# A change to a kernel

A Trainium2 kernel in Tile for eight cores. Each change is traced through the code before it is run; then its result is given, and at the end why.

## The reference

~~~python
import jax, jax.numpy as jnp
from jax import lax
import numpy as np
D_MODEL = 1024
BATCH = 1
SEQ = 256
DEPTH = 2
HEAD_DIM = 64
N_GROUPS_A = 4
N_HEADS_B = 6
N_HEADS_C = 6
W_A = N_GROUPS_A * HEAD_DIM
W_B = N_HEADS_B * HEAD_DIM
W_C = N_HEADS_C * HEAD_DIM
D_MIX = W_A + W_B + W_C
OFF_B = W_A
OFF_C = W_A + 2 * W_B
D_IN_PROJ = W_A + 2 * W_B + 3 * W_C
CHUNK = 128
CONV_WIDTH = 3
D_FF_DENSE = 2816
N_EXPERTS = 8
TOP_K = 2
D_FF_EXPERT = 3584
N_DENSE = (DEPTH + 1) // 2
N_MOE = DEPTH // 2
EPS = 1e-6
kernel_name = "hybrid_fourier_gmlp_shortconv_moe_encoder"
def rmsnorm(x, g):
    x32 = x.astype(jnp.float32)
    y = x32 * lax.rsqrt(jnp.mean(x32 * x32, axis=-1, keepdims=True) + EPS)
    return (y * g.astype(jnp.float32)).astype(x.dtype)
def layernorm(x, g, b):
    x32 = x.astype(jnp.float32)
    mu = jnp.mean(x32, axis=-1, keepdims=True)
    xc = x32 - mu
    y = xc * lax.rsqrt(jnp.mean(xc * xc, axis=-1, keepdims=True) + EPS)
    return (y * g.astype(jnp.float32) + b.astype(jnp.float32)).astype(x.dtype)
def depthwise_conv_centred(x, w):
    c = x.shape[-1]
    return lax.conv_general_dilated(
        x, w[:, None, :].astype(x.dtype), window_strides=(1,),
        padding=((CONV_WIDTH // 2, CONV_WIDTH // 2),),
        dimension_numbers=('NWC', 'WIO', 'NWC'), feature_group_count=c)
def hybrid_mixer(h, w_in, vg, vb, ws, bs, cw, w_out):
    bn, s, _ = h.shape
    p = h @ w_in
    a = p[..., :W_A].reshape(bn, s, N_GROUPS_A, HEAD_DIM).astype(jnp.float32)
    a = jnp.fft.fftn(a, axes=(1, 3), norm='ortho').real
    a = a.reshape(bn, s, W_A).astype(h.dtype)
    uv = jax.nn.gelu(p[..., OFF_B:OFF_C])
    u, v = uv[..., :W_B], uv[..., W_B:]
    v = layernorm(v, vg, vb).reshape(bn, s // CHUNK, CHUNK, N_HEADS_B, HEAD_DIM)
    z = jnp.einsum('hpq,bcqhd->bcphd', ws, v) + bs[None, None, :, :, None]
    g = u * z.reshape(bn, s, W_B)
    pc = p[..., OFF_C:]
    b_gate, c_gate, xc = pc[..., :W_C], pc[..., W_C:2 * W_C], pc[..., 2 * W_C:]
    y = b_gate * depthwise_conv_centred(c_gate * xc, cw)
    return jnp.concatenate([a, g, y], axis=-1) @ w_out
def swiglu(h, wg, wu, wd):
    return (jax.nn.silu(h @ wg) * (h @ wu)) @ wd
def moe_swiglu(h, router_w, wg, wu, wd):
    logits = (h @ router_w).astype(jnp.float32)
    top_v, top_i = lax.top_k(logits, TOP_K)
    gates = jax.nn.softmax(top_v, axis=-1)
    combine = jnp.sum(jax.nn.one_hot(top_i, N_EXPERTS, dtype=jnp.float32) * gates[..., None], axis=-2)
    combine = combine.astype(h.dtype)
    out = jnp.zeros_like(h)
    for e in range(N_EXPERTS):
        out = out + combine[..., e:e + 1] * swiglu(h, wg[e], wu[e], wd[e])
    return out
def setup_float32(seed: int = 0) -> dict:
    key = jax.random.key(0)
    ks = jax.random.split(key, 20)
    f32 = jnp.float32
    nrm = lambda k, shape, scale: jax.random.normal(k, shape, f32) * scale
    return {
        'x': nrm(ks[0], (BATCH, SEQ, D_MODEL), 1.0),
        'norm_mix_g': 1.0 + nrm(ks[1], (DEPTH, D_MODEL), 0.01),
        'w_in': nrm(ks[2], (DEPTH, D_MODEL, D_IN_PROJ), D_MODEL ** -0.5),
        'vnorm_g': 1.0 + nrm(ks[3], (DEPTH, W_B), 0.01),
        'vnorm_b': nrm(ks[4], (DEPTH, W_B), 0.01),
        'w_spatial': nrm(ks[5], (DEPTH, N_HEADS_B, CHUNK, CHUNK), CHUNK ** -0.5),
        'b_spatial': 1.0 + nrm(ks[6], (DEPTH, CHUNK, N_HEADS_B), 0.01),
        'conv_w': nrm(ks[7], (DEPTH, CONV_WIDTH, W_C), CONV_WIDTH ** -0.5),
        'w_out': nrm(ks[8], (DEPTH, D_MIX, D_MODEL), D_MIX ** -0.5),
        'norm_ffn_g': 1.0 + nrm(ks[9], (DEPTH, D_MODEL), 0.01),
        'dense_w_gate': nrm(ks[10], (N_DENSE, D_MODEL, D_FF_DENSE), D_MODEL ** -0.5),
        'dense_w_up': nrm(ks[11], (N_DENSE, D_MODEL, D_FF_DENSE), D_MODEL ** -0.5),
        'dense_w_down': nrm(ks[12], (N_DENSE, D_FF_DENSE, D_MODEL), D_FF_DENSE ** -0.5),
        'router_w': nrm(ks[13], (N_MOE, D_MODEL, N_EXPERTS), D_MODEL ** -0.5),
        'moe_w_gate': nrm(ks[14], (N_MOE, N_EXPERTS, D_MODEL, D_FF_EXPERT), D_MODEL ** -0.5),
        'moe_w_up': nrm(ks[15], (N_MOE, N_EXPERTS, D_MODEL, D_FF_EXPERT), D_MODEL ** -0.5),
        'moe_w_down': nrm(ks[16], (N_MOE, N_EXPERTS, D_FF_EXPERT, D_MODEL), D_FF_EXPERT ** -0.5),
        'norm_final_g': 1.0 + nrm(ks[17], (D_MODEL,), 0.01),
    }
def reference_float32(x, norm_mix_g, w_in, vnorm_g, vnorm_b, w_spatial, b_spatial, conv_w, w_out,
              norm_ffn_g, dense_w_gate, dense_w_up, dense_w_down, router_w,
              moe_w_gate, moe_w_up, moe_w_down, norm_final_g):
    h = x
    for i in range(DEPTH):
        hn = rmsnorm(h, norm_mix_g[i])
        h = h + hybrid_mixer(hn, w_in[i], vnorm_g[i], vnorm_b[i], w_spatial[i],
                             b_spatial[i], conv_w[i], w_out[i])
        hn = rmsnorm(h, norm_ffn_g[i])
        j = i // 2
        if i % 2 == 0:
            h = h + swiglu(hn, dense_w_gate[j], dense_w_up[j], dense_w_down[j])
        else:
            h = h + moe_swiglu(hn, router_w[j], moe_w_gate[j], moe_w_up[j], moe_w_down[j])
    return rmsnorm(h, norm_final_g)
_drawn_inputs = setup_float32
def setup_float32(seed=0):
    import zlib
    import numpy as np
    out = dict(_drawn_inputs(seed))
    spreads = {}
    factors = {'vnorm_g': 22.732,
     'vnorm_b': 27.407,
     'b_spatial': 18.722,
     'norm_final_g': 32.866,
     'norm_mix_g': 2.68,
     'norm_ffn_g': 8.0}
    for name, (base, spread) in spreads.items():
        noise = np.random.default_rng([zlib.crc32(name.encode()), seed]).standard_normal(out[name].shape)
        drawn = base * np.exp(spread * noise) if base else spread * noise
        out[name] = __import__('jax').numpy.asarray(drawn.astype(out[name].dtype))
    for name, factor in factors.items():
        out[name] = (out[name] * factor).astype(out[name].dtype)
    return out
def setup_inputs():
    return {k: jnp.asarray(v).astype(jnp.bfloat16) for k, v in setup_float32(0).items()}
def reference(**inputs):
    out = reference_float32(**{k: v.astype(jnp.float32) for k, v in inputs.items()})
    return jax.tree.map(lambda v: v.astype(jnp.bfloat16), out)
~~~

## The kernel

This version passes the check below. Parts that the changes do not touch are left out, as marked.

~~~python
import ml_dtypes
import numpy as np
import concourse.bass as bass
import concourse.tile as tile
from concourse import mybir
BF = mybir.dt.bfloat16
HF = mybir.dt.float16
F32 = mybir.dt.float32
I32 = mybir.dt.int32
U32 = mybir.dt.uint32
AF = mybir.ActivationFunctionType
OP = mybir.AluOpType
AX = mybir.AxisListType
ALL = [list(range(8))]
EPS = 1e-6
FEED = {"L0stg": 5.0, "L0yT": 4.0, "f0": 9.0, "drecv": 3.0, "m1": 3.0, "L1stg": 5.0, "L1yT": 5.0}
# ... lines 17 to 38 left out
def kernel(tc, ins, outs):
    nc = tc.nc
    V, S, G, T = nc.vector, nc.scalar, nc.gpsimd, nc.tensor
# ... lines 42 to 44 left out
    SP = nc.sync
# ... lines 46 to 52 left out
    with ExitStack() as es:
        kp = es.enter_context(tc.sbuf_pool(name="kp", bufs=1))
        wp = es.enter_context(tc.sbuf_pool(name="wp", bufs=8))
        rp = es.enter_context(tc.sbuf_pool(name="rp", bufs=2))
        ap_ = es.enter_context(tc.sbuf_pool(name="ap", bufs=9))
        def act(name, shape, dt):
            n = int(np.prod(shape[1:])) * (4 if dt == F32 else 2)
            t_ = ap_.tile([128, 1168], F32, name=name, tag="act")
            v_ = t_[:, 0 : n // 4]
            if dt != F32:
                v_ = v_.bitcast(dt)
            if len(shape) == 3:
                v_ = v_.rearrange("p (a b) -> p a b", a=shape[1])
            if len(shape) == 4:
                v_ = v_.rearrange("p (a b c) -> p a b c", a=shape[1], b=shape[2])
            return v_
        pp = es.enter_context(tc.psum_pool(name="pp", bufs=1))
# ... lines 70 to 79 stand in the diff
        S.dma_start(out=gmix0[:], in_=ins["norm_mix_g"][0].rearrange("(k p) -> p k", p=128), allow_slow_non_contiguous=True)
        SP.dma_start(out=xt[:, 0], in_=xsrc[:, 0])
        S.dma_start(out=xt[:, 1], in_=xsrc[:, 1])
        win = [mp.tile([128, 8, 304], BF, name="win") for l in range(2)]
        def load_win(l, engs):
            src = ins["w_in"][l].rearrange("(k p) f -> p k f", p=128)
            fs = []
            for k in range(8):
                fs.append((0.341, lambda e, k=k: e.dma_start(
                    out=win[l][:, k, 0:240].rearrange("p (j f) -> p j f", j=5),
                    in_=src[:, k, 256:2176].rearrange("p (j f) -> p j f", j=5)[:, :, bass.ds(c48, 48)],
                )))
            fs.append((0.73, lambda e: e.dma_start(out=win[l][:, :, 240:304], in_=src[:, :, bass.ds((pid // 2) * 64, 64)])))
            return fs
        def load_mix_consts(l):
            o = {}
            ws = mp.tile([128, 3, 128], BF, name=f"ws{l}")
            bs = mp.tile([128, 6], BF, name=f"bs{l}")
            vg = mp.tile([128, 48], BF, name=f"vg{l}")
            vb = mp.tile([128, 48], BF, name=f"vb{l}")
            cw = mp.tile([128, 3, 48], BF, name=f"cw{l}")
            wo = mp.tile([128, 8, 128], BF, name=f"wo{l}")
            wsrc = ins["w_out"][l]
            fs = [
                (0.15, lambda e: e.dma_start(out=cw[:], in_=ins["conv_w"][l, :, bass.ds(c48, 48)].partition_broadcast(128))),
                (0.07, lambda e: e.dma_start(out=vg[:], in_=ins["vnorm_g"][l, bass.ds(c48, 48)].partition_broadcast(128))),
                (0.07, lambda e: e.dma_start(out=vb[:], in_=ins["vnorm_b"][l, bass.ds(c48, 48)].partition_broadcast(128))),
                (0.06, lambda e: e.dma_start(out=bs[:], in_=ins["b_spatial"][l])),
            ]
            for i in range(3):
                fs.append((0.18, lambda e, i=i: e.dma_start(out=ws[:, i, :], in_=ins["w_spatial"][l, bass.ds((pid * 3 + i) // 4, 1)].squeeze(0))))
            fs.append((0.2, lambda e: e.dma_start(out=wo[0:48], in_=wsrc[640:1024].rearrange("(s r) n -> r s n", s=8))))
            fs.append((0.2, lambda e: e.dma_start(out=wo[48:96], in_=wsrc[256:640].rearrange("(s r) n -> r s n", s=8))))
            fs.append((0.2, lambda e: e.dma_start(out=wo[96:128], in_=wsrc[0:256].rearrange("(s r) n -> r s n", s=8))))
# ... lines 114 to 120 stand in the diff
        mc = []
        m0, fs = load_mix_consts(0)
        mc.append(m0)
        for i, (_, f) in enumerate(fs[:1]):
            f(SP)
        SP.dma_start(out=cs, in_=cs_d[:, :].rearrange("p (t f) -> p t f", t=2))
        SP.dma_start(out=cdo[:], in_=cd_d[:, :].rearrange("p (a b) -> p a b", a=2)[:, :, bass.ds((pid % 2) * 32, 32)])
        for i, (_, f) in enumerate(fs[1:]):
            f(SP)
        xo = mp.tile([128, 2, 128], BF, name="xo")
        SP.dma_start(out=xo[:], in_=xsrc[:, :, bass.ds(c128, 128)])
        gown, gob = {}, {}
        for nm, l in (("norm_ffn_g", 0), ("norm_mix_g", 1), ("norm_ffn_g", 1)):
            t_ = mp.tile([128, 1], BF, name=f"go_{nm}{l}")
            SP.dma_start(out=t_[:], in_=ins[nm][l, bass.ds(c128, 128)].unsqueeze(1), allow_slow_non_contiguous=True)
            gob[nm, l] = t_
        queue = []
        wgu = wp.tile([128, 8, 896], BF, name="wb", tag="wb")
        dg = wgu[:].rearrange("p k f -> p (k f)")[:, 0 : 8 * 704].rearrange("p (k f) -> p k f", k=8)
        for j, nm in enumerate(("dense_w_gate", "dense_w_up")):
            for h in range(2):
                queue.append((1.09, lambda e, j=j, h=h, nm=nm: e.dma_start(out=dg[:, 4 * h : 4 * h + 4, 352 * j : 352 * j + 352], in_=ins[nm][0].rearrange("(k p) f -> p k f", p=128)[:, 4 * h : 4 * h + 4])))
        wdt = wp.tile([128, 8, 896], BF, name="wb", tag="wb")
        dd = wdt[:].rearrange("p k f -> p (k f)")[:, 0 : 3 * 1024].rearrange("p (k f) -> p k f", k=3)
        queue.append((1.59, lambda e: e.dma_start(out=dd[:, 0:2], in_=ins["dense_w_down"][0, 0:256].rearrange("(k p) f -> p k f", p=128))))
        queue.append((0.57, lambda e: e.dma_start(out=dd[0:96, 2], in_=ins["dense_w_down"][0, 256:352])))
        queue += load_win(1, None)
        m1, fs = load_mix_consts(1)
        mc.append(m1)
        queue += fs
        rw = kp.tile([128, 8], BF, name="rw")
        queue.append((0.06, lambda e: e.dma_start(out=rw[:], in_=ins["router_w"][0])))
        grow = kp.tile([128, 128], BF, name="grow")
        queue.append((0.1, lambda e: e.dma_start(out=grow[:], in_=ins["norm_ffn_g"][1, bass.ds(c128, 128)].partition_broadcast(128))))
        gfin = kp.tile([128, 128], BF, name="gfin")
        queue.append((0.1, lambda e: e.dma_start(out=gfin[:], in_=ins["norm_final_g"][bass.ds(c128, 128)].partition_broadcast(128))))
        moe = [[None] * 3 for e in range(4)]
        def load_moe(eng, e, j, h):
            if h == 0:
                w = wp.tile([128, 8, 896], BF, name="wb", tag="wb")
# ... lines 161 to 168 left out
        for e in range(4):
            for j in range(3):
                for h in range(4):
                    queue.append((1.39 if j < 2 or h == 0 else 1.59 if h < 3 else 0.8, lambda eng, e=e, j=j, h=h: load_moe(eng, e, j, h)))
        def feed(after, us):
            first = True
            while queue and us > 0:
                c, f = queue.pop(0)
                d = f(SP)
                if first:
# ... lines 179 to 213 stand in the diff
            ms = kp.tile([128, 2], F32, name=name + "m")
            V.tensor_scalar(out=ms[:], in0=ssq, scalar1=1.0 / 1024, scalar2=EPS, op0=OP.mult, op1=OP.add)
# ... lines 216 to 340 stand in the diff
        def add_res(acc, name, pool=None):
            h = (pool or mp).tile([128, 256], F32, name=name)
            V.tensor_tensor(out=h[:], in0=acc, in1=hres[:], op=OP.add)
            return h
        def squares(h, name):
            sq = kp.tile([128, 256], BF, name="sq")
            S.activation(sq[:], h[:], AF.Square)
            o = pb[6][:, 0:2]
# ... lines 349 to 374 stand in the diff
            p = pb[f]
# ... lines 376 to 381 stand in the diff
            S.activation(sg[0:n], gs[0:n], AF.Silu)
            us = mp.tile([128, 256], F32, name="us")
            V.tensor_tensor(out=us[0:n], in0=p[0:n, 256:512], in1=rbc[0:n], op=OP.mult)
            V.tensor_tensor(out=hid[0:n, f, :], in0=us[0:n], in1=sg[0:n], op=OP.mult)
        dsend = act("dsend", [128, 8, 256], HF)
        for d in range(8):
            p = pb[3 + d // 2][:, 256 * (d % 2) : 256 * (d % 2) + 256]
            for f in range(3):
# ... lines 390 to 402 stand in the diff
        ep = es.enter_context(tc.sbuf_pool(name="ep", bufs=1, reuse_waits="tile"))
        ysb = ep.tile([128, 8, 768], BF, name="ysb")
        G.memset(ysb[:], 0.0)
        rwg = kp.tile([128, 8], F32, name="rwg")
        V.tensor_scalar(out=rwg[:], in0=rw[:], scalar1=gown["norm_ffn_g", 1][:, 0:1], scalar2=None, op0=OP.mult)
        hown = kp.tile([128, 2, 128], F32, name="hown")
        pay = kp.tile([128, 146], F32, name="paym")
        for t in range(2):
            T.transpose(pb[0][:, 128 * t : 128 * t + 128], hres[:, 128 * t : 128 * t + 128], idf)
        for t in range(2):
            T.matmul(pb[1][:, 8 * t : 8 * t + 8], lhsT=hres[:, 128 * t : 128 * t + 128], rhs=rwg[:], start=True, stop=True)
# ... lines 414 to 421 stand in the diff
        L = kp.tile([128, 2, 8], F32, name="Lg")
        mx = kp.tile([128, 2, 8], F32, name="mx")
        mi = kp.tile([128, 2, 8], U32, name="mi")
        mif = kp.tile([128, 2, 2], F32, name="mif")
        oh = kp.tile([128, 2, 2, 8], F32, name="oh")
        mask = kp.tile([128, 2, 8], BF, name="mask")
        for t in range(2):
            V.tensor_scalar(out=L[:, t], in0=rsum[:, 8 * t : 8 * t + 8], scalar1=r[:, t : t + 1], scalar2=None, op0=OP.mult)
            V.max(out=mx[:, t], in_=L[:, t])
            V.max_index(out=mi[:, t], in_max=mx[:, t], in_values=L[:, t])
        V.tensor_copy(mif[:], mi[:, :, 0:2])
        for t in range(2):
            for j in range(2):
                V.tensor_scalar(out=oh[:, t, j], in0=iota[:, 0:8], scalar1=mif[:, t, j : j + 1], scalar2=None, op0=OP.is_equal)
        V.tensor_tensor(out=mask[:], in0=oh[:, :, 0], in1=oh[:, :, 1], op=OP.add)
        pc = pb[2]
        T.matmul(pc[:, 0:8], lhsT=tri, rhs=mask[:, 0], start=True, stop=True)
        T.matmul(pc[:, 8:16], lhsT=tri, rhs=mask[:, 1], start=True, stop=False)
        T.matmul(pc[:, 8:16], lhsT=ones[:], rhs=mask[:, 0], start=False, stop=True)
        for t in range(2):
            T.matmul(pc[:, 16:24], lhsT=ones[:], rhs=mask[:, t], start=(t == 0), stop=(t == 1))
# ... lines 443 to 448 left out
        for e in range(1, 4):
            V.tensor_tensor(out=off[:, :, e : e + 1], in0=off[:, :, e - 1 : e], in1=cv[:, :, e - 1 : e], op=OP.add)
        pos = kp.tile([128, 2, 8], F32, name="pos")
        V.tensor_tensor(out=pos[:], in0=pc[:, 0:16].rearrange("p (t e) -> p t e", t=2), in1=off[:].rearrange("p g e -> p (g e)").unsqueeze(1).to_broadcast([128, 2, 8]), op=OP.add)
        pm = kp.tile([128, 2, 2, 8], F32, name="pm")
        for t in range(2):
            V.tensor_tensor(out=pm[:, t], in0=oh[:, t], in1=pos[:, t].unsqueeze(1).to_broadcast([128, 2, 8]), op=OP.mult)
        slot = kp.tile([128, 2, 2], F32, name="slot")
        V.tensor_reduce(out=slot[:], in_=pm[:], axis=AX.X, op=OP.add)
        own = kp.tile([1, 8], I32, name="own")
        V.tensor_scalar(out=own[0:1, 0:4], in0=cnt[0:1, bass.ds(vg4, 4)], scalar1=1.0, scalar2=None, op0=OP.max)
        ofo = kp.tile([1, 8], F32, name="ofo")
        V.tensor_copy(ofo[:], off[0:1].rearrange("p g e -> p (g e)"))
        V.tensor_scalar(out=ofo[0:1, 4:8], in0=ofo[0:1, 4:8], scalar1=-512.0, scalar2=None, op0=OP.add)
        V.tensor_copy(own[0:1, 4:8], ofo[0:1, bass.ds(vg4, 4)])
        pe1 = kp.tile([128, 2, 8], F32, name="pe1")
        V.scalar_tensor_tensor(out=pe1[:], in0=pc[:, 0:16].rearrange("p (t e) -> p t e", t=2), scalar=1.0, in1=mask[:], op0=OP.add, op1=OP.mult)
        pown = kp.tile([128, 2, 4], F32, name="pown")
        V.tensor_scalar(out=pown[:], in0=pe1[:, :, bass.ds(vg4, 4)], scalar1=-1.0, scalar2=None, op0=OP.add)
        sel = act("sel", [128, 2, 4, 256], BF)
        for e in range(4):
            for t in range(2):
                V.tensor_scalar(out=sel[:, t, e], in0=iota[:, 0:256], scalar1=pown[:, t, e : e + 1], scalar2=r[:, t : t + 1], op0=OP.is_equal, op1=OP.mult)
        ET = mybir.EngineType
        def vloads(eng, lo, hi):
            return nc.values_load_multi_w_load_instructions(own[0:1, lo : lo + 4], engines=[eng], min_val=0, max_val=hi, skip_runtime_bounds_check_because="counts of 256 tokens")[1]
        tn = vloads(ET.PE, 0, 256)
        vn_ = vloads(ET.DVE, 0, 256)
        sn_ = vloads(ET.Activation, 0, 256)
        vo = vloads(ET.DVE, 4, 512)
        so = vloads(ET.Activation, 4, 512)
        sr = [T.shape_register(e) for e in range(4)]
        vr = [V.shape_register(e) for e in range(4)]
        ar = [S.shape_register(e) for e in range(4)]
# ... lines 483 to 490 stand in the diff
                p = pb[(4 * e + k // 2) % 6]
                o = p[:, 256 * (k % 2) : 256 * (k % 2) + 256].shape_from_register(sr[e])
                for t in range(2):
                    T.matmul(o, lhsT=hg2[:, k, 64 * t : 64 * t + 64].bitcast(HF), rhs=sel[:, t, e, :].shape_from_register(sr[e]), start=(t == 0), stop=(t == 1))
                if k % 4 == 1:
                    V.tensor_copy(xgs[e][:, k - 1 : k + 1, :].shape_from_register(vr[e]), p[:].rearrange("p (a b) -> p a b", a=2).shape_from_register(vr[e]))
                elif k % 4 == 3:
                    S.activation(xgs[e][:, k - 1 : k + 1, :].shape_from_register(ar[e]), p[:].rearrange("p (a b) -> p a b", a=2).shape_from_register(ar[e]), AF.Copy)
        th = kp.tile([128, 2], F32, name="th")
        dif = kp.tile([128, 2], F32, name="dif")
        V.tensor_tensor(out=dif[:], in0=mx[:, :, 0], in1=mx[:, :, 1], op=OP.subtract)
        S.activation(th[:], dif[:], AF.Tanh, scale=0.5)
        gate = kp.tile([128, 2, 2], F32, name="gate")
        V.tensor_scalar(out=gate[:, :, 0], in0=th[:], scalar1=0.5, scalar2=0.5, op0=OP.mult, op1=OP.add)
        V.tensor_scalar(out=gate[:, :, 1], in0=th[:], scalar1=-0.5, scalar2=0.5, op0=OP.mult, op1=OP.add)
        selg = act("selg", [128, 2, 1024], HF)
        PT = act("PT", [128, 8, 256], HF)
        for t in range(2):
            s1 = ep.tile([128, 1024], HF, name="sg1")
            s2 = ep.tile([128, 1024], HF, name="sg2")
            V.tensor_scalar(out=s1[:], in0=iota[:], scalar1=slot[:, t, 0:1], scalar2=gate[:, t, 0:1], op0=OP.is_equal, op1=OP.mult)
            V.tensor_scalar(out=s2[:], in0=iota[:], scalar1=slot[:, t, 1:2], scalar2=gate[:, t, 1:2], op0=OP.is_equal, op1=OP.mult)
            G.tensor_tensor(out=selg[:, t], in0=s1[:], in1=s2[:], op=OP.add)
        bank = 0
        for e in range(4):
            wg, wu, wd = moe[e]
            hd = ep.tile([128, 7, 256], BF, name="hd", bufs=2)
            rx = [xgs[e][:, k, :].shape_from_register(sr[e]) for k in range(8)]
            for f in range(7):
                p = pb[bank % 6]
                bank += 1
                for q, w in ((0, wg), (1, wu)):
                    o = p[:, 256 * q : 256 * q + 256].shape_from_register(sr[e])
                    for k in range(8):
                        T.matmul(o, lhsT=w[:, k, 128 * f : 128 * f + 128], rhs=rx[k], start=(k == 0), stop=(k == 7))
                sg = ep.tile([128, 256], F32, name="sg", bufs=3)
                S.activation(sg[:], p[:, 0:256], AF.Silu)
                V.tensor_tensor(out=hd[:, f, :], in0=p[:, 256:512], in1=sg[:], op=OP.mult)
            for d in range(8):
                p = pb[6 + (d // 2) % 2]
                q = d % 2
                o = p[:, 256 * q : 256 * q + 256].shape_from_register(sr[e])
                for f in range(7):
                    T.matmul(o, lhsT=wd[:, f, 128 * d : 128 * d + 128], rhs=hd[:, f, :].shape_from_register(sr[e]), start=(f == 0), stop=(f == 6))
                if q:
                    pv = p[:].rearrange("p (a b) -> p a b", a=2)
                    if (d // 2) % 2:
                        S.activation(ysb[:, d - 1 : d + 1, bass.ds(so[e], 256)], pv, AF.Copy)
                    else:
                        V.tensor_copy(ysb[:, d - 1 : d + 1, bass.ds(vo[e], 256)], pv)
            if e == 1:
                for gq in range(8):
                    pt = pb[bank % 6][:].bitcast(HF)
                    bank += 1
                    for t in range(2):
                        T.transpose(pt[:, 128 * t : 128 * t + 128], selg[:, t, 128 * gq : 128 * gq + 128], ident)
                    V.tensor_copy(PT[:, gq, :], pt[:, 0:256])
        yrh = [alltoall(f"yr{h}", ysb[:, :, 256 * h : 256 * h + 256], 256) for h in range(2)]
        ysum = ep.tile([128, 8, 128], HF, name="ysum")
        for gq in range(8):
            g_, q = gq // 4, gq % 4
            p = pb[gq // 4][:, 128 * q : 128 * q + 128]
            for s in range(4):
                T.matmul(p, lhsT=yrh[q // 2][:, 4 * g_ + s, 128 * (q % 2) : 128 * (q % 2) + 128], rhs=ident, start=(s == 0), stop=(s == 3))
            if q == 3:
                eng_out = ysum[:, 4 * g_ : 4 * g_ + 4, :].rearrange("p a b -> p (a b)")
                if g_:
                    S.activation(eng_out, pb[1][:], AF.Copy)
                else:
                    V.tensor_copy(eng_out, pb[0][:])
        for t in range(2):
            for gq in range(8):
                T.matmul(pb[2][:, 128 * t : 128 * t + 128], lhsT=PT[:, gq, 128 * t : 128 * t + 128], rhs=ysum[:, gq, :], start=(gq == 0), stop=(gq == 7))
        hf = kp.tile([128, 256], F32, name="hf")
        V.tensor_tensor(out=hf[:], in0=pb[2][:, 0:256], in1=hown[:].rearrange("p a b -> p (a b)"), op=OP.add)
        payf = kp.tile([128, 130], F32, name="payf")
        V.tensor_tensor(out=payf[:, 0:128].bitcast(BF).rearrange("p (a b) -> p a b", a=2), in0=hf[:].rearrange("p (a b) -> p a b", a=2), in1=gfin[:].unsqueeze(1).to_broadcast([128, 2, 128]), op=OP.mult)
        jf = kp.tile([128, 256], BF, name="jf")
        for t in range(2):
            S.activation(jf[:, 128 * t : 128 * t + 128], hf[:, 128 * t : 128 * t + 128], AF.Square, accum_out=payf[:, 128 + t : 129 + t])
        ha = allgather("ha", payf[:], [130], F32)
        ssf = kp.tile([128, 2], F32, name="ssf")
        V.tensor_reduce(out=ssf[:], in_=ha[:, :, 128:130].rearrange("p s c -> p c s"), axis=AX.X, op=OP.add)
        rf = rms_r(ssf[:], "fin")
        hv = ha[:, :, 0:128].bitcast(BF).rearrange("p s (t d) -> p t s d", t=2)
        ot = act("ot", [128, 2, 1024], BF)
        ov = ot.rearrange("p t (s d) -> p t s d", s=8)
        S.activation(ov[:, 1, 0:5], hv[:, 1, 0:5], AF.Copy, scale=rf[:, 1:2])
        V.tensor_scalar(out=ov[:, 0], in0=hv[:, 0], scalar1=rf[:, 0:1], scalar2=None, op0=OP.mult)
        V.tensor_scalar(out=ov[:, 1, 5:8], in0=hv[:, 1, 5:8], scalar1=rf[:, 1:2], scalar2=None, op0=OP.mult)
        for t in range(2):
            SP.dma_start(out=outs[0][0, 128 * t : 128 * t + 128, :], in_=ot[:, t])
~~~

## The check

Each version is built for the chip and then run in the instruction-level simulator with its race detector on. The run must end, and the outputs must be finite and agree with the reference within bounds. A version can fail by a data race, a semaphore race, a deadlock, NaN or inf, wrong values, a read of memory that it has not written, or a refusal by the build. The simulator fills memory that was never written with NaN and refuses most reads of bytes that still belong to an earlier tile. Tile gives a tile its slot at its first write; tiles of one tag take their slots in the order in which the code first writes them, while other ready work may be reordered; a deadlock over slots is found when the kernel is built.

## Change 1, to the kernel above

~~~diff
--- before.py
+++ after.py
@@ -70,10 +70,34 @@
         es2 = ExitStack()
         mp = es2.enter_context(tc.sbuf_pool(name="mp", bufs=1))
         pb = [pp.tile([128, 512], F32, name=f"pb{i}") for i in range(8)]
+        order = tc.manual_schedule()
+        es.enter_context(order)
+        dcol = kp.tile([128, 128], F32, name="dcol")
+        G.iota(dcol[:], pattern=[[1, 128]], base=0, channel_multiplier=-1, allow_small_or_imprecise_dtypes=True)
+        iota = kp.tile([128, 1024], HF, name="iota")
+        G.iota(iota[:], pattern=[[1, 1024]], base=0, channel_multiplier=0, allow_small_or_imprecise_dtypes=True)
+        wsrc_t = kp.tile([128, 512], BF, name="warm")
+        V.memset(wsrc_t[:], 1.0)
+        ones = kp.tile([128, 128], BF, name="ones")
+        V.memset(ones[:], 1.0)
+        onef = kp.tile([128, 128], F32, name="onef")
+        V.memset(onef[:], 1.0)
+        mhalf = kp.tile([128, 2], F32, name="mhalf")
+        V.memset(mhalf[:], -0.5)
+        dummy = kp.tile([128, 8], F32, name="dummy")
+        V.memset(dummy[:], 0.0)
+        def band(name, dt, val, op=OP.is_equal):
+            t_ = kp.tile([128, 128], dt, name=name)
+            V.tensor_scalar(out=t_[:], in0=dcol[:], scalar1=float(val), scalar2=None, op0=op)
+            return t_[:]
+        def warm(n, bank):
+            for _ in range(n):
+                T.matmul(pb[bank][:], lhsT=ones[:], rhs=wsrc_t[:], start=True, stop=True)
+        def table(fn):
+            S.activation(dummy[:, 4:5], dummy[:, 0:1], fn)
+        identb = band("identb", BF, 0)
         for i in range(8):
             V.memset(pb[i][:], 0.0)
-        order = tc.manual_schedule(engines={mybir.EngineType.SP, mybir.EngineType.Pool})
-        es.enter_context(order)
         xt = act("xt", [128, 2, 1024], BF)
         xsrc = ins["x"][0].rearrange("(t p) d -> p t d", p=128)
         gmix0 = mp.tile([128, 8], BF, name="gmix0")
@@ -114,7 +138,8 @@
             o.update(ws=ws, bs=bs, vg=vg, vb=vb, cw=cw, wo=wo)
             return o, fs
         for i, (_, f) in enumerate(load_win(0, None)):
-            f(S if i % 2 else SP)
+            f(S if i in (1, 3) else SP)
+        table(AF.Gelu_apprx_tanh)
         cs_t = mp.tile([128, 2, 512], HF, name="cs")
         cs = cs_t[:]
         cdo = mp.tile([64, 2, 32], HF, name="cdo")
@@ -179,35 +204,20 @@
                     tc.add_manual_dep(d.ins, after.ins.name, mybir.DependencyInfo(mybir.DependencyClass.Sync, mybir.DependencyReason.DATA), reason="loads follow the exchange")
                 first = False
                 us -= c
-        ones = kp.tile([128, 128], BF, name="ones")
-        V.memset(ones[:], 1.0)
-        onef = kp.tile([128, 128], F32, name="onef")
-        V.memset(onef[:], 1.0)
-        mhalf = kp.tile([128, 2], F32, name="mhalf")
-        V.memset(mhalf[:], -0.5)
-        dcol = kp.tile([128, 128], F32, name="dcol")
-        G.iota(dcol[:], pattern=[[1, 128]], base=0, channel_multiplier=-1, allow_small_or_imprecise_dtypes=True)
-        iota = kp.tile([128, 1024], HF, name="iota")
-        G.iota(iota[:], pattern=[[1, 1024]], base=0, channel_multiplier=0, allow_small_or_imprecise_dtypes=True)
-        def band(name, dt, val, op=OP.is_equal):
-            t_ = kp.tile([128, 128], dt, name=name)
-            V.tensor_scalar(out=t_[:], in0=dcol[:], scalar1=float(val), scalar2=None, op0=op)
-            return t_[:]
-        identb = kp.tile([128, 128], BF, name="identb")
-        V.tensor_scalar(out=identb[:], in0=dcol[:], scalar1=0.0, scalar2=None, op0=OP.is_equal)
         def prep_mix(l):
             m = mc[l]
             wsT = mp.tile([128, 3, 128], HF, name=f"wsT{l}")
             pt = pb[7][:].bitcast(BF)
             for i in range(3):
-                T.transpose(pt[:, 128 * i : 128 * i + 128], m["ws"][:, i, :], identb[:])
-            V.tensor_copy(wsT[:].rearrange("p a b -> p (a b)"), pt[:, 0:384])
+                T.transpose(pt[:, 128 * i : 128 * i + 128], m["ws"][:, i, :], identb)
             rs = mp.tile([128, 3], F32, name=f"rs{l}")
             V.tensor_reduce(out=rs[:], in_=m["ws"][:], axis=AX.X, op=OP.add)
+            V.tensor_copy(wsT[:].rearrange("p a b -> p (a b)"), pt[:, 0:384])
             bsg = mp.tile([128, 3], F32, name=f"bsg{l}")
-            cz = mp.tile([128, 48], F32, name=f"cz{l}")
+            cz = mp.tile([128, 48], HF, name=f"cz{l}")
             for i in range(3):
                 V.tensor_copy(bsg[:, i : i + 1], m["bs"][:, bass.ds((vpid * 3 + i) // 4, 1)])
+            for i in range(3):
                 V.tensor_scalar(out=cz[:, 16 * i : 16 * i + 16], in0=m["vb"][:, 16 * i : 16 * i + 16], scalar1=rs[:, i : i + 1], scalar2=bsg[:, i : i + 1], op0=OP.mult, op1=OP.add)
             m.update(wsT=wsT, cz=cz)
         def rms_r(ssq, name):
@@ -216,125 +226,134 @@
             r = kp.tile([128, 2], F32, name=name + "r")
             G.tensor_tensor(out=r[:], in0=ms[:], in1=mhalf[:], op=OP.pow)
             return r
+        warm(9, 7)
         gm = mp.tile([128, 8], F32, name="gm")
         V.tensor_copy(gm[:], gmix0[:])
         xT = act("xT", [128, 8, 256], HF)
-        for k in range(8):
-            pt = pb[k % 4][:].bitcast(BF)
-            for t in range(2):
-                T.transpose(pt[:, 128 * t : 128 * t + 128], xt[:, t, 128 * k : 128 * k + 128], identb[:])
-            if k % 2:
-                S.activation(xT[:, k, :], pt[:, 0:256], AF.Copy, scale=gm[:, k : k + 1])
-            else:
-                V.tensor_scalar(out=xT[:, k, :], in0=pt[:, 0:256], scalar1=gm[:, k : k + 1], scalar2=None, op0=OP.mult)
         ssq0 = mp.tile([128, 2], F32, name="ssq0")
         for t in range(2):
             j = rp.tile([128, 1024], BF, name="junk")
             S.activation(j[:], xt[:, t, :], AF.Square, accum_out=ssq0[:, t : t + 1])
-        hres = mp.tile([128, 256], F32, name="hres0")
-        pt = pb[4][:].bitcast(BF)
-        for t in range(2):
-            T.transpose(pt[:, 128 * t : 128 * t + 128], xo[:, t, :], identb[:])
-        V.tensor_copy(hres[:], pt[:, 0:256])
+        for k in range(8):
+            pt = pb[k % 4 + 2][:].bitcast(BF)
+            for t in range(2):
+                T.transpose(pt[:, 128 * t : 128 * t + 128], xt[:, t, 128 * k : 128 * k + 128], identb)
+            V.tensor_scalar(out=xT[:, k, :], in0=pt[:, 0:256], scalar1=gm[:, k : k + 1], scalar2=None, op0=OP.mult)
         r0 = rms_r(ssq0[:], "x")
         ident = band("ident", HF, 0)
         sup, sdn = band("sup", HF, 1), band("sdn", HF, -1)
         eup, edn = band("eup", HF, -127), band("edn", HF, 127)
-        prep_mix(0)
-        gf = {}
-        for kk in gob:
-            t_ = kp.tile([128, 1], F32, name=f"gf_{kk[0]}{kk[1]}")
-            V.tensor_copy(t_[:], gob[kk][:])
-            gown[kk] = t_
-        def allgather(name, pay, shape, dt, big=True, after=None, us=0):
+        hres0 = mp.tile([128, 256], F32, name="hres0")
+        def late0():
+            prep_mix(0)
+            pt = pb[4][:].bitcast(BF)
+            for t in range(2):
+                T.transpose(pt[:, 128 * t : 128 * t + 128], xo[:, t, :], identb)
+            V.tensor_copy(hres0[:], pt[:, 0:256])
+            for kk in gob:
+                t_ = kp.tile([128, 1], F32, name=f"gf_{kk[0]}{kk[1]}")
+                V.tensor_copy(t_[:], gob[kk][:])
+                gown[kk] = t_
+        def exchange(name, pay, shape, dt, us, big, a2a, fill=None):
             out = act(name, [128, 8] + shape, dt) if big else kp.tile([128, 8] + shape, dt, name=name)[:]
-            f = "R p f -> S p R f"
+            kw = dict(rearrange="R p S f -> S p R f") if a2a else dict(repeat="R p f -> S p R f")
             with tc.collective(replica_groups=ALL, shared_outs=[out], sems=1) as cc:
-                inc = cc.remote_dma_broadcast_einops(out, pay, remote_sem=cc.sems[0], repeat=f)
-                feed(after, us)
+                inc = cc.remote_dma_broadcast_einops(out, pay, remote_sem=cc.sems[0], **kw)
+                feed(G.memset(dummy[:, 6:7], 0.0), us)
+                if fill:
+                    fill()
                 cc.wait_inc(cc.sems[0], inc, acquire=[out])
             return out
-        def alltoall(name, pay, n, after=None, us=0):
-            out = act(name, [128, 8, n], pay.dtype)
-            with tc.collective(replica_groups=ALL, shared_outs=[out], sems=1) as cc:
-                inc = cc.remote_dma_broadcast_einops(out, pay, remote_sem=cc.sems[0], rearrange="R p S f -> S p R f")
-                feed(after, us)
-                cc.wait_inc(cc.sems[0], inc, acquire=[out])
-            return out
-        def mixer(l, hT, r):
+        def allgather(name, pay, shape, dt, big=True, us=0, fill=None):
+            return exchange(name, pay, shape, dt, us, big, False, fill)
+        def alltoall(name, pay, n, us=0, fill=None):
+            return exchange(name, pay, [n], pay.dtype, us, True, True, fill)
+        def mixer(l, hT, r, fill=None):
             m = mc[l]
             nm = f"L{l}"
             ps = [pb[0], pb[1]]
-            for t in range(2):
-                for k in range(8):
+            for k in range(8):
+                for t in range(2):
                     T.matmul(ps[t][:, 0:304], lhsT=hT[k][:, 128 * t : 128 * t + 128], rhs=win[l][:, k, :], start=(k == 0), stop=(k == 7))
             u = mp.tile([128, 2, 48], F32, name="m_u")
             v = mp.tile([128, 2, 48], F32, name="m_v")
             st = mp.tile([128, 4], F32, name="m_st")
             jk = mp.tile([128, 48], F32, name="m_jk")
-            for t in range(2):
-                S.activation(v[:, t, :], ps[t][:, 48:96], AF.Gelu_apprx_tanh, scale=r[:, t : t + 1], accum_out=st[:, 2 * t : 2 * t + 1])
-                last = V.scalar_tensor_tensor(out=jk[:], in0=v[:, t, :], scalar=1.0, in1=v[:, t, :], op0=OP.mult, op1=OP.mult, accum_out=st[:, 2 * t + 1 : 2 * t + 2])
-            stg = allgather(nm + "stg", st[:], [4], F32, big=False, after=last, us=FEED[nm + "stg"])
             mix = mp.tile([128, 2, 128], HF, name="m_mix")
             cxw = mp.tile([128, 2, 3, 48], HF, name="m_cxw")
             br = mp.tile([128, 2, 48], F32, name="m_br")
             a = mp.tile([128, 2, 64], HF, name="m_a")
-            for t in range(2):
-                rt = r[:, t : t + 1]
-                S.activation(u[:, t, :], ps[t][:, 0:48], AF.Gelu_apprx_tanh, scale=rt)
-                V.tensor_scalar(out=a[:, t, :], in0=ps[t][:, 240:304], scalar1=rt, scalar2=None, op0=OP.mult)
-                xr = mp.tile([128, 48], F32, name=f"xr{t}")
-                cx = mp.tile([128, 48], F32, name=f"cx{t}")
-                S.activation(xr[:], ps[t][:, 192:240], AF.Copy, scale=rt)
-                V.scalar_tensor_tensor(out=cx[:], in0=ps[t][:, 144:192], scalar=rt, in1=xr[:], op0=OP.mult, op1=OP.mult)
-                V.tensor_tensor(out=cxw[:, t], in0=cx[:].unsqueeze(1).to_broadcast([128, 3, 48]), in1=m["cw"][:], op=OP.mult)
-                S.activation(br[:, t, :], ps[t][:, 96:144], AF.Copy, scale=rt)
+            vv = mp.tile([128, 2, 48], F32, name="m_vv")
+            for t in range(2):
+                S.activation(v[:, t, :], ps[t][:, 48:96], AF.Gelu_apprx_tanh, scale=r[:, t : t + 1], accum_out=st[:, 2 * t : 2 * t + 1])
+            for t in range(2):
+                V.tensor_scalar(out=a[:, t, :], in0=ps[t][:, 240:304], scalar1=r[:, t : t + 1], scalar2=None, op0=OP.mult)
+            for t in range(2):
+                V.scalar_tensor_tensor(out=jk[:], in0=v[:, t, :], scalar=1.0, in1=v[:, t, :], op0=OP.mult, op1=OP.mult, accum_out=st[:, 2 * t + 1 : 2 * t + 2])
             for t in range(2):
                 T.matmul(pb[2][0:64, :], lhsT=a[:, t, :], rhs=cs[:, t, :], start=(t == 0), stop=(t == 1))
-            fsb = mp.tile([64, 512], HF, name="m_fsb")
-            S.activation(fsb[:], pb[2][0:64, :], AF.Copy)
-            for t in range(2):
-                o = pb[3][:, 48 * t : 48 * t + 48]
-                mm = [(ident, t, 1), (sup, t, 0), (sdn, t, 2)]
-                mm.append((eup, 0, 0) if t == 1 else (edn, 1, 2))
-                for i, (mat, ti, j) in enumerate(mm):
-                    T.matmul(o, lhsT=mat, rhs=cxw[:, ti, j, :], start=(i == 0), stop=(i == 3))
-            V.tensor_tensor(out=mix[:, :, 0:48], in0=pb[3][:, 0:96].rearrange("p (t f) -> p t f", t=2), in1=br[:], op=OP.mult)
-            for t in range(2):
-                o = pb[4][:, 32 * t : 32 * t + 32]
-                for q in range(2):
-                    T.matmul(o, lhsT=fsb[:, 256 * q + 128 * t : 256 * q + 128 * t + 128], rhs=cdo[:, q, :], start=(q == 0), stop=(q == 1))
-            V.tensor_copy(mix[:, :, 96:128], pb[4][:, 0:64].rearrange("p (t f) -> p t f", t=2))
+            def during():
+                xrs = []
+                for t in range(2):
+                    xr = mp.tile([128, 48], F32, name=f"xr{t}")
+                    S.activation(xr[:], ps[t][:, 192:240], AF.Copy, scale=r[:, t : t + 1])
+                    xrs.append(xr)
+                for t in range(2):
+                    cx = mp.tile([128, 48], F32, name=f"cx{t}")
+                    V.scalar_tensor_tensor(out=cx[:], in0=ps[t][:, 144:192], scalar=r[:, t : t + 1], in1=xrs[t][:], op0=OP.mult, op1=OP.mult)
+                    V.tensor_tensor(out=cxw[:, t], in0=cx[:].unsqueeze(1).to_broadcast([128, 3, 48]), in1=m["cw"][:], op=OP.mult)
+                fsb = mp.tile([64, 512], HF, name="m_fsb")
+                S.activation(fsb[:], pb[2][0:64, :], AF.Copy)
+                for t in range(2):
+                    S.activation(u[:, t, :], ps[t][:, 0:48], AF.Gelu_apprx_tanh, scale=r[:, t : t + 1])
+                for t in range(2):
+                    S.activation(br[:, t, :], ps[t][:, 96:144], AF.Copy, scale=r[:, t : t + 1])
+                for t in range(2):
+                    o = pb[3][:, 48 * t : 48 * t + 48]
+                    mm = [(ident, t, 1), (sup, t, 0), (sdn, t, 2)]
+                    mm.append((eup, 0, 0) if t == 1 else (edn, 1, 2))
+                    for i, (mat, ti, j) in enumerate(mm):
+                        T.matmul(o, lhsT=mat, rhs=cxw[:, ti, j, :], start=(i == 0), stop=(i == 3))
+                for t in range(2):
+                    o = pb[4][:, 32 * t : 32 * t + 32]
+                    for q in range(2):
+                        T.matmul(o, lhsT=fsb[:, 256 * q + 128 * t : 256 * q + 128 * t + 128], rhs=cdo[:, q, :], start=(q == 0), stop=(q == 1))
+                if fill:
+                    fill()
+                V.tensor_tensor(out=vv[:], in0=v[:], in1=m["vg"][:].unsqueeze(1).to_broadcast([128, 2, 48]), op=OP.mult)
+                V.tensor_tensor(out=mix[:, :, 0:48], in0=pb[3][:, 0:96].rearrange("p (t f) -> p t f", t=2), in1=br[:], op=OP.mult)
+                V.tensor_copy(mix[:, :, 96:128], pb[4][:, 0:64].rearrange("p (t f) -> p t f", t=2))
+                T.matmul(pb[5][:, 0:96].rearrange("p (t f) -> p t f", t=2), lhsT=ident, rhs=m["cz"][:].unsqueeze(1).to_broadcast([128, 2, 48]), start=True, stop=False)
+                warm(7, 6)
+            stg = allgather(nm + "stg", st[:], [4], F32, big=False, us=FEED[nm + "stg"], fill=during)
             sm = mp.tile([128, 4], F32, name="m_sm")
             V.tensor_reduce(out=sm[:], in_=stg[:].rearrange("p s c -> p c s"), axis=AX.X, op=OP.add)
+            V.tensor_scalar(out=sm[:], in0=sm[:], scalar1=1.0 / 384, scalar2=None, op0=OP.mult)
             sm2 = sm[:].rearrange("p (t c) -> p t c", t=2)
-            mean = mp.tile([128, 2], F32, name="m_mean")
-            V.tensor_scalar(out=mean[:], in0=sm2[:, :, 0], scalar1=1.0 / 384, scalar2=None, op0=OP.mult)
             msq = mp.tile([128, 2], F32, name="m_msq")
-            V.tensor_tensor(out=msq[:], in0=mean[:], in1=mean[:], op=OP.mult)
+            V.tensor_tensor(out=msq[:], in0=sm2[:, :, 0], in1=sm2[:, :, 0], op=OP.mult)
             var = mp.tile([128, 2], F32, name="m_var")
-            V.scalar_tensor_tensor(out=var[:], in0=sm2[:, :, 1], scalar=1.0 / 384, in1=msq[:], op0=OP.mult, op1=OP.subtract)
-            V.tensor_scalar(out=var[:], in0=var[:], scalar1=EPS, scalar2=None, op0=OP.add)
+            V.scalar_tensor_tensor(out=var[:], in0=sm2[:, :, 1], scalar=EPS, in1=msq[:], op0=OP.add, op1=OP.subtract)
             rv = mp.tile([128, 2], F32, name="m_rv")
             G.tensor_tensor(out=rv[:], in0=var[:], in1=mhalf[:], op=OP.pow)
-            vn = mp.tile([128, 2, 48], F32, name="m_vn")
+            nm_ = mp.tile([128, 2], F32, name="m_nm")
+            V.tensor_scalar(out=nm_[:], in0=sm2[:, :, 0], scalar1=-1.0, scalar2=None, op0=OP.mult)
+            vd = mp.tile([128, 2, 48], F32, name="m_vd")
             vng = mp.tile([128, 2, 48], HF, name="m_vng")
             for t in range(2):
-                V.tensor_scalar(out=vn[:, t, :], in0=v[:, t, :], scalar1=mean[:, t : t + 1], scalar2=rv[:, t : t + 1], op0=OP.subtract, op1=OP.mult)
-            V.tensor_tensor(out=vng[:], in0=vn[:], in1=m["vg"][:].unsqueeze(1).to_broadcast([128, 2, 48]), op=OP.mult)
+                V.scalar_tensor_tensor(out=vd[:, t, :], in0=m["vg"][:], scalar=nm_[:, t : t + 1], in1=vv[:, t, :], op0=OP.mult, op1=OP.add)
+            V.tensor_scalar(out=vng[:, 0, :], in0=vd[:, 0, :], scalar1=rv[:, 0:1], scalar2=None, op0=OP.mult)
+            S.activation(vng[:, 1, :], vd[:, 1, :], AF.Copy, scale=rv[:, 1:2])
             pz = pb[5][:, 0:96].rearrange("p (t f) -> p t f", t=2)
             for i in range(3):
-                T.matmul(pz[:, :, 16 * i : 16 * i + 16], lhsT=m["wsT"][:, i, :], rhs=vng[:, :, 16 * i : 16 * i + 16], start=True, stop=True)
-            z = mp.tile([128, 2, 48], F32, name="m_z")
-            V.tensor_tensor(out=z[:], in0=pz, in1=m["cz"][:].unsqueeze(1).to_broadcast([128, 2, 48]), op=OP.add)
-            V.tensor_tensor(out=mix[:, :, 48:96], in0=z[:], in1=u[:], op=OP.mult)
+                T.matmul(pz[:, :, 16 * i : 16 * i + 16], lhsT=m["wsT"][:, i, :], rhs=vng[:, :, 16 * i : 16 * i + 16], start=False, stop=(i == 2))
+            V.tensor_tensor(out=mix[:, :, 48:96], in0=pz, in1=u[:], op=OP.mult)
             pt = pb[6][:].bitcast(HF)
             for t in range(2):
                 T.transpose(pt[:, 128 * t : 128 * t + 128], mix[:, t, :], ident)
             yp = mp.tile([128, 256], HF, name="m_yp")
-            last = V.tensor_copy(yp[:], pt[:, 0:256])
-            yT = allgather(nm + "yT", yp[:], [256], HF, after=last, us=FEED[nm + "yT"])
+            V.tensor_copy(yp[:], pt[:, 0:256])
+            yT = allgather(nm + "yT", yp[:], [256], HF, us=FEED[nm + "yT"], fill=lambda: warm(7, 7))
             for s in range(8):
                 T.matmul(pb[7][:, 0:256], lhsT=m["wo"][:, s, :], rhs=yT[:, s, :], start=(s == 0), stop=(s == 7))
             return pb[7][:, 0:256]
@@ -349,26 +368,30 @@
             for t in range(2):
                 T.matmul(o[:, t : t + 1], lhsT=sq[:, 128 * t : 128 * t + 128], rhs=ones[:, 0:1], start=True, stop=True)
             return o
-        def share_h(h, g, name):
+        def share_h(h, g, name, fill=None):
             pay = mp.tile([128, 130], F32, name="pay")
             V.tensor_scalar(out=pay[:, 0:128].bitcast(HF), in0=h[:], scalar1=g[:, 0:1], scalar2=None, op0=OP.mult)
-            last = V.tensor_copy(pay[:, 128:130], squares(h, name))
-            hg = allgather(name + "hg", pay[:], [130], F32, after=last, us=FEED[name])
+            V.tensor_copy(pay[:, 128:130], squares(h, name))
+            hg = allgather(name + "hg", pay[:], [130], F32, us=FEED[name], fill=fill)
             ssq = mp.tile([128, 2], F32, name=name + "ss")
             V.tensor_reduce(out=ssq[:], in_=hg[:, :, 128:130].rearrange("p s c -> p c s"), axis=AX.X, op=OP.add)
             r = rms_r(ssq[:], name)
             return [hg[:, s, 0:128].bitcast(HF) for s in range(8)], r
-        acc = mixer(0, [xT[:, k, :] for k in range(8)], r0)
+        acc = mixer(0, [xT[:, k, :] for k in range(8)], r0, fill=late0)
+        hres = hres0
         hres = add_res(acc, "hres1")
-        hT, r = share_h(hres, gown["norm_ffn_g", 0], "f0")
         idf = band("idf", F32, 0)
+        def fill_f0():
+            table(AF.Silu)
+            warm(8, 7)
+        hT, r = share_h(hres, gown["norm_ffn_g", 0], "f0", fill=fill_f0)
         tri = band("tri", HF, 0, OP.is_gt)
         rbc = mp.tile([128, 256], F32, name="rbc")
+        diag = []
         for t in range(2):
             dg_ = mp.tile([128, 128], F32, name=f"diag{t}")
             V.tensor_scalar(out=dg_[:], in0=idf, scalar1=r[:, t : t + 1], scalar2=None, op0=OP.mult)
-            T.matmul(pb[5][:, 128 * t : 128 * t + 128], lhsT=onef[:], rhs=dg_[:], start=True, stop=True)
-        V.tensor_copy(rbc[:], pb[5][:, 0:256])
+            diag.append(dg_)
         hid = mp.tile([128, 3, 256], HF, name="hid")
         for f in range(3):
             n = 128 if f < 2 else 96
@@ -376,6 +399,10 @@
             for q in range(2):
                 for k in range(8):
                     T.matmul(p[0:n, 256 * q : 256 * q + 256], lhsT=dg[:, k, 352 * q + 128 * f : 352 * q + 128 * f + n], rhs=hT[k], start=(k == 0), stop=(k == 7))
+            if f == 0:
+                for t in range(2):
+                    T.matmul(pb[5][:, 128 * t : 128 * t + 128], lhsT=onef[:], rhs=diag[t][:], start=True, stop=True)
+                V.tensor_copy(rbc[:], pb[5][:, 0:256])
             gs = mp.tile([128, 256], F32, name="gs")
             V.tensor_tensor(out=gs[0:n], in0=p[0:n, 0:256], in1=rbc[0:n], op=OP.mult)
             sg = mp.tile([128, 256], F32, name="sgd")
@@ -390,13 +417,16 @@
                 n = 128 if f < 2 else 96
                 T.matmul(p, lhsT=dd[0:n, f, 128 * d : 128 * d + 128], rhs=hid[0:n, f, :], start=(f == 0), stop=(f == 2))
             if d % 2:
-                last = S.activation(dsend[:, d - 1 : d + 1, :].rearrange("p a b -> p (a b)"), pb[3 + d // 2][:], AF.Copy)
-        drecv = alltoall("drecv", dsend, 256, after=last, us=FEED["drecv"])
-        prep_mix(1)
+                S.activation(dsend[:, d - 1 : d + 1, :].rearrange("p a b -> p (a b)"), pb[3 + d // 2][:], AF.Copy)
+        def fill_dr():
+            table(AF.Gelu_apprx_tanh)
+            prep_mix(1)
+            warm(6, 1)
+        drecv = alltoall("drecv", dsend, 256, us=FEED["drecv"], fill=fill_dr)
         for s in range(8):
             T.matmul(pb[0][:, 0:256], lhsT=ident, rhs=drecv[:, s, :], start=(s == 0), stop=(s == 7))
         hres = add_res(pb[0][:, 0:256], "hres2")
-        hT, r = share_h(hres, gown["norm_mix_g", 1], "m1")
+        hT, r = share_h(hres, gown["norm_mix_g", 1], "m1", fill=lambda: warm(8, 7))
         acc = mixer(1, hT, r)
         hres = add_res(acc, "hres3", kp)
         es2.close()
@@ -414,8 +444,12 @@
         V.tensor_copy(hown[:].rearrange("p a b -> p (a b)"), pb[0][:, 0:256])
         V.tensor_tensor(out=pay[:, 0:128].bitcast(HF).rearrange("p (a b) -> p a b", a=2), in0=pb[0][:, 0:256].rearrange("p (a b) -> p a b", a=2), in1=grow[:].unsqueeze(1).to_broadcast([128, 2, 128]), op=OP.mult)
         V.tensor_copy(pay[:, 128:144], pb[1][:, 0:16])
-        last = V.tensor_copy(pay[:, 144:146], squares(hres, "mo"))
-        hg2 = allgather("hg2", pay[:], [146], F32, after=last, us=1000)
+        V.tensor_copy(pay[:, 144:146], squares(hres, "mo"))
+        def fill_hg2():
+            for i in (6, 7):
+                V.memset(pb[i][:], 0.0)
+            warm(6, 3)
+        hg2 = allgather("hg2", pay[:], [146], F32, us=1000, fill=fill_hg2)
         rsum = kp.tile([128, 18], F32, name="rsum")
         V.tensor_reduce(out=rsum[:], in_=hg2[:, :, 128:146].rearrange("p s c -> p c s"), axis=AX.X, op=OP.add)
         r = rms_r(rsum[:, 16:18], "mo")
@@ -483,8 +517,6 @@
         T.move_shape(sr, [[(1, tn[e])] for e in range(4)])
         V.move_shape(vr, [[(1, vn_[e]), (256, 2)] for e in range(4)])
         S.move_shape(ar, [[(1, sn_[e]), (256, 2)] for e in range(4)])
-        for i in (6, 7):
-            V.memset(pb[i][:], 0.0)
         xgs = [act(f"xg{e}", [128, 8, 256], BF) for e in range(4)]
         for e in range(4):
             for k in range(8):
~~~

### Trace

**Step 1, the hunks in order.**
- Hunk 1: `tc.manual_schedule()` loses its engine list. Constants move up; `wsrc_t`, `dummy`, `warm` (`n` 512-column matmuls into a named bank) and `table` appear.
- Hunk 2: win loads 1 and 3 go on S, the rest on SP; a Gelu table call follows.
- Hunk 3: constants leave; `prep_mix` is reordered and `cz` becomes HF.
- Hunk 4: `warm(9, 7)`; xT transposes use pb[2..5]; `late0` collects prep_mix(0), the hres0 transposes (pb[4]) and gown. `exchange` gains `fill` and a Pool memset of `dummy[:, 6:7]`. The mixer moves work into `during`, uses `vv`, `vd` and `nm_`, and starts pb[5] from `cz`.
- Hunk 5: `share_h` takes a fill; the rbc matmuls move after f == 0.
- Hunk 6: `fill_dr` holds prep_mix(1) and warm on pb[1].
- Hunks 7 and 8: `fill_hg2` clears pb[6] and pb[7] and warms pb[3]; the old memsets go.

**Step 2, early constants.** Does a reader precede a writer? `dcol` is written by G.iota before `band` reads it. `ones` and `wsrc_t` have memsets before `warm(9, 7)`. `dummy[:, 0:1]` comes from `V.memset(dummy[:], 0.0)`, and `table` writes column 4 only. `warm` writes [128, 512] fp32, which is 2048 bytes, one bank, with a 128-column bf16 lhsT. Legal.

**Step 3, xT.** k = 0 uses pb[2], k = 3 uses pb[5], k = 4 returns to pb[2], k = 7 uses pb[5]. Each bank is copied by `V.tensor_scalar(out=xT[:, k, :]...)` before the reuse four trips on, and Tile tracks that access. `gm` is written above. Nothing is lost here.

**Step 4, names set late.** `late0` sets `m["wsT"]`, `m["cz"]`, `hres0` and `gown`. The first readers are `rhs=m["cz"]` (in `during`, after `fill()`), the `wsT` matmuls (after the exchange), `hres = hres0` (after the mixer returns) and `gown["norm_ffn_g", 0]` in the later share_h. All lie after the call `fill()`. For l = 1, prep_mix(1) runs in `fill_dr`, before mixer(1).

**Step 5, banks inside `during` for l = 0.** Does `late0` use a bank that still holds live data? PE order in `during` is:
1. conv matmuls into `pb[3][:, 48 * t : 48 * t + 48]`, columns 0 to 95;
2. Fourier matmuls into `pb[4][:, 32 * t : 32 * t + 32]`: t = 0 gives columns 0 to 31, t = 1 gives 32 to 63;
3. `if fill: fill()`, which is `late0`.

In `late0`, prep_mix(0) transposes into pb[7], whose only earlier content is the warm output. Then come:
`pt = pb[4][:].bitcast(BF)` and
`T.transpose(pt[:, 128 * t : 128 * t + 128], xo[:, t, :], identb)`.

t = 0 covers bf16 elements 0 to 127, bytes 0 to 255, which are fp32 columns 0 to 63. t = 1 covers bytes 256 to 511, columns 64 to 127. The t = 0 transpose therefore covers exactly the 64 columns holding the Fourier result.

**Step 6, is the result read before that?** The only reader is `V.tensor_copy(mix[:, :, 96:128], pb[4][:, 0:64]...)`, and it stands after `if fill: fill()`. No copy of pb[4] lies between the Fourier matmuls and `late0`. Could some order save it? The copy is traced after the transposes, so its dependency is on them. The TensorE page of the Trainium skill says matmuls start and complete in program order, so the transposes land last. The PSUM page says a transpose of 2-byte elements overwrites and never accumulates. The Fourier values are gone on every schedule.

**Step 7, what is read instead.** Each fp32 word holds two neighbouring bf16 values of transposed xo, the odd token in the upper half. Column 0 reads as roughly x[token 1], column 31 as x[token 63], column 63 as x[token 127], each in this core's 128 channels, which lie on the partitions. These are finite numbers of order 1, so neither NaN nor an unwritten read arises. The accesses are ordered through Tile's tracking, so there is no race either.

**Step 8, does it reach the output?** `mix[:, :, 96:128]` is transposed into `yp`, gathered as yT, and multiplied by `wo[96:128]`, the rows for `wsrc[0:256]`. All 256 Fourier channels of layer 0 are replaced on all cores. How large is the error? norm_mix_g of 2.68 gives Fourier values of order 2. The g branch is scaled by 22.7, 27.4 and 18.7 and is some tens. With w_out at 1/32, the error in h is about sqrt(256) · 2 / 32 ≈ 1, against some 25 from g, so a few percent in every token. It then passes the dense layer, layer 1 and a top-2 choice, where close logits can swap experts. That exceeds bf16 rounding by a wide margin, though the bounds are not printed.

**Step 9, the rest of the mixer.** `sm` is scaled by 1/384, so var = E[v²] + EPS − mean². `vd` = −mean·vg + v·vg, then times rv: equal to the old form. For pb[5], the cz matmul with start=True covers columns 0 to 95 and clears the bank's `has_written` bits, not its data. The three later ones use start=False and add on disjoint 16-column pieces. `warm(7, 6)` touches pb[6] only. In layer 1 no fill is passed, so pb[4] survives there.

**Step 10, other fills.** `fill_f0` warms pb[7] after add_res has read it, and m1 warms it after prep_mix(1) has copied it into `wsT`. `fill_dr` warms pb[1], whose dense output was consumed before dsend, and uses pb[7] for prep_mix. The rbc use of pb[5] precedes the dsend matmuls into pb[5]. `fill_hg2` clears pb[6] after the payload copy of squares and pb[7] after hres3; both clears precede the MoE partial writes.

**Step 11, waiting.** In `during`, ACT makes both xr before V needs them, and pb[2] is finished by PE from inputs traced earlier. The feed's Pool memset precedes the SP loads tied to it, and the Pool wait comes after. No cycle shows in the printed lines; `load_moe` is partly left out.

**Step 12, weighing.** The pb[4] overwrite is certain on every schedule and finite. Nothing printed fails earlier. The forecast is wrong values; the remaining doubt is the size of the bounds and how the builder treats the widened manual schedule.

Verdict before the run: it gives wrong values (chance of passing: 6 in 100).

### Result

The version gave wrong values.

~~~text
AssertionError: relative error 7.169455e-02 > 2e-2
assert 0.07169455455221393 < 0.02
~~~

## Trying a fix

Steps 5 to 8 found this fault: the 0.0717 against 0.02 is the output's relative error after `late0` overwrites `pb[4]` columns 0 to 63. The repair needs a bank without live data at that point; `pb[6]` holds none until `warm(7, 6)` and the mix transposes.

~~~diff
--- before.py
+++ after.py
@@ -247,5 +247,5 @@
         def late0():
             prep_mix(0)
-            pt = pb[4][:].bitcast(BF)
+            pt = pb[6][:].bitcast(BF)
             for t in range(2):
                 T.transpose(pt[:, 128 * t : 128 * t + 128], xo[:, t, :], identb)
~~~

The Fourier sums now stay in `pb[4]` until they are copied into `mix`. The copy into `hres0` precedes `warm(7, 6)` in traced order, so Tile makes the warm matmuls wait for it. No tile is added and no space is taken. The remaining risk is a second numerical fault under the 0.0717, for instance in the `cz` accumulation in `pb[5]`; the recount of that part finds none, so a pass is likely. Chance of passing: 93 in 100.

The patched version passed the check.

The run bears out the cause: with the `pt` bank as the one line changed, the outputs agree within 0.02; the patched version was not run on a chip. The patch cures the fault and keeps every other line of the change. It gives up only a little freedom: `warm(7, 6)` must now wait for the copy into `hres0`. `pb[5]` would also do, since the `cz` matmul starts it afresh after the fill.

## Why change 1 failed

Within one tile, Tile orders the accesses to a bank in the order in which the code makes them, but it keeps no value that a later write covers before its reader is traced. Before the change, `V.tensor_copy(hres[:], pt[:, 0:256])` emptied the bank before the mixer was called.

A chip would be harmed too (not run), by the two rules that step 6 takes from the Trainium skill's TensorE and PSUM pages.

The trace in hindsight. Steps 5 and 6 decided it and hold: the bytes of the t = 0 transpose are those of the Fourier result, and the copy to `mix` is traced after the fill.

Step 11 is false in "the Pool wait comes after". `cc.wait_inc(cc.sems[0], inc, acquire=[out])` sets no `block_collective`, so it executes nothing on Pool. This core's later accesses to `out`, and the end of the kernel, wait for the count.

Step 1 is false in its numbers from "Hunk 6" on: the diff has nine hunks, `fill_dr` is in the seventh, and `fill_hg2` and the removed memsets are in the eighth and the ninth. The rbc matmuls that it lists under hunk 5 leave in the fifth and come back in the sixth.

Step 8's "a few percent" fits the reported error, and the message's bound of 2e-2 settles the doubt in steps 8 and 12 over the size of the bounds. Step 11 left `load_moe` open as partly unprinted. The patched version keeps the widened manual schedule and passes, so that schedule was not this failure.

To carry over. When a block that borrows a fixed PSUM bank is moved into a callback, list the banks already written but not yet copied out at the call point, and compare byte ranges across dtypes. Two TensorE writes from different row tiles apart, Tile's ordering keeps such an overwrite free of races, yet the earlier values are still lost.
